# A change to a kernel

A Trainium2 kernel in raw Bass. Each change is traced through the code before it is run; then its result is given, and at the end why.

## The inputs

From the reference program:

~~~python
D_MODEL = 1024
BATCH = 1
SEQ = 512
DEPTH = 1
HEAD_DIM = 64
A_GROUPS = ((128, 1), (512, 4), (2048, 16))
A_HEADS = 4
B_Q_HEADS = 8
B_KV_HEADS = 2
B_GROUP = B_Q_HEADS // B_KV_HEADS
B_WINDOW = 128
C_HEADS = 4
X_HEADS = 4
MEM_LEN = 256
D_FF = -(-8 * D_MODEL // (3 * 256)) * 256
NUM_BUCKETS = 32
MAX_DISTANCE = 2048
BLOCK = 128
N_A_BIAS = len(A_GROUPS) * A_HEADS
N_BIAS_HEADS = N_A_BIAS + B_Q_HEADS
FGATE_BIAS = 3.0
NEG_INF = -1e30
LN_EPS = 1e-5
ALPHA = (2 * DEPTH) ** 0.25
BETA = (8 * DEPTH) ** -0.25
IN_SPLITS = (
    len(A_GROUPS) * A_HEADS * HEAD_DIM,
    len(A_GROUPS) * A_HEADS * HEAD_DIM,
    len(A_GROUPS) * A_HEADS * HEAD_DIM,
    B_Q_HEADS * HEAD_DIM,
    B_KV_HEADS * HEAD_DIM,
    B_KV_HEADS * HEAD_DIM,
    C_HEADS * HEAD_DIM,
    C_HEADS * HEAD_DIM,
    C_HEADS * HEAD_DIM,
    C_HEADS,
    3 * D_MODEL,
)
IN_WIDTH = sum(IN_SPLITS)
SPLIT_POINTS = [int(p) for p in np.cumsum(IN_SPLITS)[:-1]]
~~~

The reference program's inputs, by name, type and shape:

~~~text
x: float32 [1, 512, 1024]
mem: float32 [1, 256, 1024]
w_in: float32 [1, 1024, 6916]
b_in: float32 [1, 6916]
attn_sinks: float32 [1, 8]
w_branch_a: float32 [1, 256, 1024]
w_branch_b: float32 [1, 512, 1024]
w_branch_c: float32 [1, 256, 1024]
w_mix_out: float32 [1, 1024, 1024]
ln1_g: float32 [1, 1024]
ln1_b: float32 [1, 1024]
w_xq: float32 [1, 1024, 256]
w_xkv: float32 [1, 1024, 512]
w_xo: float32 [1, 256, 1024]
ln2_g: float32 [1, 1024]
ln2_b: float32 [1, 1024]
w_ffn_in: float32 [1, 1024, 5632]
w_ffn_out: float32 [1, 2816, 1024]
ln3_g: float32 [1, 1024]
ln3_b: float32 [1, 1024]
rel_bias: float32 [32, 20]
~~~

## The kernel

This version passes the check below. Parts that the changes do not touch are left out, as marked.

~~~python
from contextlib import ExitStack
import numpy as np
import concourse.bass as bass
from concourse import mybir
from concourse.alu_op_type import AluOpType as ALU
F32 = mybir.dt.float32
F32R = mybir.dt.float32r
BF16 = mybir.dt.bfloat16
ACT = mybir.ActivationFunctionType
P = 128
D = 1024
SEQ = 512
MEM = 256
DH = 64
KT = D // P
TT = SEQ // P
# ... lines 17 to 60 left out
T_QA, T_KA, T_KC, T_QB, T_N = 0, 6, 12, 16, 22
# ... lines 62 to 67 left out
PVBC = 18
PQB = 22
PG = 31
PM = 63
PKX = 71
PXQ = 73
PVX = 75
PXO = 77
PF = 79
PO = PF + 2 * (D_FF // P)
P_END = PO + D_FF // P
N_PAIR = D // 256
FF_T = D_FF // P
FF_PAIR = FF_T // 2
FRONT = ([("piece", 18), ("scores", 0), ("piece", 19), ("scores", 1), ("piece", 20), ("scores", 2), ("piece", 21),
          ("scores", 3), ("piece", 22), ("piece", 23), ("piece", 24), ("forward", 0), ("piece", 25), ("piece", 26),
          ("piece", 27), ("back", 0), ("piece", 28), ("piece", 29), ("piece", 30)])
# ... lines 85 to 90 stand in the diff
N_SELF = 12
N_GROUP_PAIRS = 22
C_AT = [0, 128, 384, 768]
C_SCORES_AT = [10, 12, 14, 16]
def band_groups(base):
    own = [base + band_at(t) + (P if t else 0) for t in range(TT)]
    prev = [None] + [base + band_at(t) for t in range(1, TT)]
    return [([own[0], prev[1], own[1], prev[2]], [(0, 0, 256, 0), (1, 256, 256, 128)]),
            ([own[2], prev[3], own[3]], [(2, 0, 256, 256), (3, 256, 128, 384)])]
def head_units(h):
    base = 2048 * h
    return ([("A0", h, 0, 0, 128, base), ("A0", h, 1, 128, 256, base + 128)],
            [("A0", h, 2, 0, 256, base + 384), ("A0", h, 3, 256, 256, base + 640)],
            [("A1", h, s, s * P, P, base + 896 + s * P) for s in range(TT)],
            [("A2", h, s, s * P, P, base + 1408 + s * P) for s in range(TT)])
def make_jobs():
    jobs = []
    for h in range(N_AH):
        base, pair, part = 2048 * h, h - h % 2, h % 2
        even, odd = head_units(pair), head_units(pair + 1)
        banks = [even[2 * part], odd[2 * part], even[2 * part + 1], odd[2 * part + 1]]
# ... lines 112 to 152 left out
def front_for_splitters():
    order, split = [], PVBC
    for i, (what, n) in enumerate(FRONT):
# ... lines 156 to 168 left out
def build_layer(nc, A, out):
# ... lines 170 to 176 left out
    bank_list = [(j, b) for j, (banks, _, _) in enumerate(JOBS) for b in range(len(banks))]
    bank_index = {jb: n for n, jb in enumerate(bank_list)}
# ... lines 179 to 184 left out
    for j, (_, groups, _) in enumerate(JOBS):
# ... lines 186 to 191 left out
    group_index = {jg: n for n, jg in enumerate(group_list)}
    acc_end, acc_of, acc_kind, acc_open = [], {}, [], {}
    for n, (j, g) in enumerate(group_list):
# ... lines 195 to 224 left out
    with ExitStack() as ctx:
        def sem(name):
            return ctx.enter_context(nc.semaphore(name))
# ... lines 228 to 233 left out
        xt_hi = sb("xt_hi", [P, KT, SEQ], F32R)
        xt_lo = sb("xt_lo", [P, KT, SEQ], F32R)
# ... lines 236 to 248 left out
        rstd = sb("rstd", [P, TT])
# ... lines 250 to 268 left out
        norm_part = sb("norm_part", [P, D])
# ... lines 270 to 305 left out
        with ExitStack() as keep:
            resid = sb("resid", [P, TT, D], F32, keep)
            gb = sb("gb", [P, 2, D], F32, keep)
# ... lines 309 to 312 left out
            with ExitStack() as st:
# ... lines 314 to 337 left out
                ox_hi = sb("ox_hi", [P, 2, SEQ], F32R, st)
                ox_lo = sb("ox_lo", [P, 2, SEQ], F32R, st)
# ... lines 340 to 342 left out
        ps = ctx.enter_context(nc.psum_tensor("ps", [P, 8, 512], F32))
        raw_in = [sem(f"raw_in{i}") for i in range(2)]
        first_in = sem("first_in")
        hi_done, lo_done, piece_done = sem("hi_done"), sem("lo_done"), sem("piece_done")
        x_in = [sem(f"x_in{t}") for t in range(TT)]
        mem_in, small_in, resid_in = sem("mem_in"), sem("small_in"), sem("resid_in")
        const_ready = sem("const_ready")
        turned, turn_hi, turn_lo = sem("turned"), sem("turn_hi"), sem("turn_lo")
        mem_turned, mem_hi, mem_lo = sem("mem_turned"), sem("mem_hi"), sem("mem_lo")
        seg_ps, seg_ready, seg_out, table_in = sem("seg_ps"), sem("seg_ready"), sem("seg_out"), sem("table_in")
        proj_out = sem("proj_out")
        score_ps = sem("score_ps")
        neg_ready, exp_done, rsum_ready = sem("neg_ready"), sem("exp_done"), sem("rsum_ready")
        prob_dve, prob_pool = sem("prob_dve"), sem("prob_pool")
        esink_done = sem("esink_done")
        pt_ps, pt_act, pt_dve, av_done = sem("pt_ps"), sem("pt_act"), sem("pt_dve"), sem("av_done")
        acc_act, acc_dve = sem("acc_act"), sem("acc_dve")
        recip_wide, recip_ps, recip_out = sem("recip_wide"), sem("recip_ps"), sem("recip_out")
        dve_step = sem("dve_step")
        pool_step = sem("pool_step")
        parts_ready, moved_ps, diff_ready, comb_exp = sem("parts_ready"), sem("moved_ps"), sem("diff_ready"), sem("comb_exp")
        fparts_ready, back_ps, factor_ready = sem("fparts_ready"), sem("back_ps"), sem("factor_ready")
        abs_ready, act_f, lparts_ready, cum_ps, cum_ready, cumt_ps, cumt_out = (
            sem("abs_ready"), sem("act_f"), sem("lparts_ready"), sem("cum_ps"), sem("cum_ready"), sem("cumt_ps"), sem("cumt_out"))
        o_hi_done, o_lo_done = sem("o_hi_done"), sem("o_lo_done")
        o_ab_hi, o_ab_lo = sem("o_ab_hi"), sem("o_ab_lo")
# ... lines 369 to 374 stand in the diff
        xm_done, ox_hi_done, oxl_done = sem("xm_done"), sem("ox_hi_done"), sem("oxl_done")
        silu_done, h_done = sem("silu_done"), sem("h_done")
        stored = sem("stored")
        def stat_col(kind, h, t):
            if kind == "X":
                return 48 + h * TT + t
            return {"B": 0, "C": 32}[kind] + h * TT + t
        POOL_SCALES = (1, 3)
        def prob_at(kind, at, cols):
            return (probx if kind == "X" else prob)[:, at // 2048, at % 2048:at % 2048 + cols]
        def scale_units(j):
            for kind, h, t, _, cols, at in JOBS[j][2]:
                if kind == "A0":
                    f = factor[:, t, 0, h:h + 1]
                else:
                    f = factor_s[:, 0 if kind == "A1" else 1, t, h:h + 1]
                yield prob_at(kind, at, cols), f
# ... lines 392 to 411 left out
        def acc_half(kind, h):
            i = (h + (kind in ("A1", "A2"))) % 2
            return slice(64 * i, 64 * i + 64)
# ... lines 415 to 421 left out
        def split_slot(p):
            for first, n, hi, lo in ((PM + 2, 4, x_hi, x_lo), (PKX, 2, k_hi, k_lo), (PXQ, 2, c_hi, c_lo), (PXO + 1, 1, k_hi, k_lo)):
                if first <= p < first + n:
                    return hi[:, p - first, :], lo[:, p - first, :]
            if p == PXO:
                return c_hi[:, 2, :], c_lo[:, 2, :]
            if PF + 2 <= p < PF + 4:
                return c_hi[:, PF + 3 - p, :], c_lo[:, PF + 3 - p, :]
            if PO + FF_T - N_TAIL <= p < PO + FF_T - 2:
                i = 2 * (p - (PO + FF_T - N_TAIL))
                return (x[:, i:i + 2, :].rearrange("p k c -> p (k c)") for x in (xt_hi, xt_lo))
            return w_hi[p % 2][:, :], w_lo[p % 2][:, :]
        def slot_spent(p):
# ... lines 435 to 440 left out
            if PXQ <= p < PVX or p == PXO:
                return PM + 8
            if PVX <= p < PXO:
                return p - 5
            if p == PXO + 1:
                return PKX + 1
            if PF <= p < PF + 2:
                return p - 3
            if PF + 2 <= p < PF + 4:
# ... lines 450 to 455 left out
        def raw_piece(p):
            hi, lo = split_slot(p)
# ... lines 458 to 468 left out
        def is_tile_piece(p):
            return PQA <= p < PVBC or PQB <= p < PM or PKX <= p < PVX or PF <= p < PO
# ... lines 471 to 478 left out
        def chunk_loads(c):
# ... lines 480 to 510 left out
            if p < PXO:
# ... lines 512 to 523 left out
        def _(sp):
# ... lines 525 to 530 left out
            def load(c):
                if c >= 2:
                    sp.wait_ge(lo_done, last_piece(c - 2) + 1)
                for dst, src in chunk_loads(c):
                    sp.dma_start(dst, src).then_inc(raw_in[c % 2], 16)
            load(1)
            for dst, src in ((b_rows[0:30, :], A["b_in"][0:1, 0:30 * P].rearrange("a (n p) -> (a n) p", p=P)),
# ... lines 538 to 543 left out
                sp.dma_start(dst, src).then_inc(small_in, 16)
# ... lines 545 to 561 left out
            for i in range(N_PAIR):
                for q in range(4):
                    sp.wait_ge(lo_done, i * 8 + (PG + 2 * q - 2))
# ... lines 565 to 571 left out
            for c in range(CM, CF):
                load(c)
                if c == CM:
                    sp.wait_ge(o_ab_lo, N_OUT_AB)
                    sp.wait_ge(o_lo_done, KT - N_OUT_AB)
                    sp.dma_start(resid[:, :, :], A["x"][0].rearrange("(t p) n -> p t n", p=P)).then_inc(resid_in, 16)
                    for i, w in enumerate(("ln1_g", "ln1_b")):
                        sp.dma_start(gb[:, i, :], A[w][0:1, :].to_broadcast([P, D])).then_inc(gb_in, 16)
            sp.wait_ge(norm_done, TT)
            for i, w in enumerate(("ln2_g", "ln2_b")):
                sp.dma_start(gb[:, i, :], A[w][0:1, :].to_broadcast([P, D])).then_inc(gb_in, 16)
            for i in range(FF_PAIR):
                for q in range(2):
                    sp.wait_ge(lo_done, i * 4 + (PF + 2 * q - 2))
# ... lines 586 to 588 left out
            sp.wait_ge(norm_done, 2 * TT)
            for i, w in enumerate(("ln3_g", "ln3_b")):
                sp.dma_start(gb[:, i, :], A[w][0:1, :].to_broadcast([P, D])).then_inc(gb_in, 16)
            for n in range(FF_PAIR):
                sp.wait_ge(lo_done, PO + 2 * n - 2)
                sp.dma_start(raw[n % 2][:, :].rearrange("p (k c) -> p k c", k=2),
                             w_f2[:, 2 * n:2 * n + 2, :]).then_inc(raw_in[n % 2], 16)
            for t in range(TT - 1):
                sp.wait_ge(norm_done, 2 * TT + t + 1)
                sp.dma_start(out[0, t * P:(t + 1) * P, :], resid[:, t, :]).then_inc(stored, 16)
            for c in range(2):
                sp.wait_ge(norm_done, 3 * TT + c)
                cols = slice(512 * c, 512 * c + 512)
                sp.dma_start(out[0, (TT - 1) * P:, cols], resid[:, TT - 1, cols]).then_inc(stored, 16)
            sp.wait_ge(stored, 16 * (TT + 1))
        @block.gpsimd
        def _(pool):
# ... lines 606 to 635 left out
            def scale_probs(j):
                for v, f in scale_units(j):
                    pool.tensor_scalar(v, v, f, None, ALU.mult).then_inc(prob_pool, 1)
# ... lines 639 to 673 left out
            for n in range(3 * TT):
# ... lines 675 to 679 left out
                pool.tensor_tensor(rstd[:, t:t + 1], var[:, t:t + 1], half[:, 0:1], ALU.pow).then_inc(rstd_done, 1)
        @block.scalar
        def _(act):
# ... lines 683 to 692 left out
            def turn_drain(n, count):
                t, hf = n // 2, n % 2
                act.wait_ge(turned, count + 1)
                act.copy(xt_hi[:, 4 * hf:4 * hf + 4, t * P:(t + 1) * P],
                         ps[:, 2 * t + hf, :].rearrange("p (k c) -> p k c", k=4)).then_inc(turn_hi, 1)
            def exps(j, b):
                units = JOBS[j][0][b]
                first = bank_units_end[(j, b)] - len(units)
                for u, (kind, h, t, _, cols, at) in enumerate(units):
# ... lines 702 to 713 left out
            def pt_drain(n):
                if pt_count(n)[0] is pt_act:
# ... lines 716 to 734 left out
            def cross_hi(u):
                cols = slice(256 * (u % 2), 256 * (u % 2) + 256)
                act.wait_ge(xm_done, u + 1)
                act.copy(ox_hi[:, u // 2, cols], xm[:, cols]).then_inc(ox_hi_done, 1)
# ... lines 739 to 752 left out
            for what, n in front_for_splitters():
# ... lines 754 to 756 left out
                elif what == "scores":
# ... lines 758 to 761 left out
                elif what == "piece":
# ... lines 763 to 767 left out
                elif what == "forward":
# ... lines 769 to 790 left out
            def gate_iteration(i, last, first=False):
                for q in range(8):
# ... lines 793 to 796 left out
                    elif not (first and q == 0):
# ... lines 798 to 822 left out
            def square(n):
                t = n % TT
                act.wait_ge(mean_done, n + 1)
                act.activation(squares[:, :], resid[:, t, :], ACT.Square, bias=neg_mean[:, t:t + 1],
# ... lines 827 to 829 left out
            def turn_tile(k, t):
                for hf in range(2):
                    turn_drain(2 * t + hf, 2 * TT * k + 2 * t + hf)
# ... lines 833 to 835 left out
            turn_tile(1, 0)
            square(2)
            turn_tile(1, 1)
            turn_tile(1, 2)
# ... lines 840 to 844 left out
            turn_tile(1, 3)
            split(PXO)
            split(PXO + 1)
# ... lines 848 to 851 left out
            split(PF)
# ... lines 853 to 855 left out
            split(PF + 1)
# ... lines 857 to 863 left out
            turn_tile(2, 0)
            turn_tile(2, 1)
            square(TT + 2)
            split(PF + 2)
            split(PF + 3)
            square(TT + 3)
            turn_tile(2, 2)
            turn_tile(2, 3)
            F_BASE = [arrive_at[CF - 2], arrive_at[CF - 1]]
            def ffn_split(i, q, wrap):
                p = PF + q
# ... lines 875 to 879 left out
            def ffn_iteration(i, first=False, last=False):
                for q in range(4):
                    if last and q == 3:
                        split(PO)
                    elif not (first and q < 3):
                        ffn_split(i, (q + 1) % 4, (q + 1) // 4)
                    if q < 2:
                        act.wait_ge(piece_done, i * 4 + (PF + q + 1))
# ... lines 888 to 899 left out
        def _(dve):
# ... lines 901 to 907 left out
            def rest_of(p):
                dve.wait_ge(hi_done, p + 1)
                src, hi, lo = raw_piece(p)
                dve.tensor_tensor(lo, src, f32(hi), ALU.subtract).then_inc(lo_done, 1)
            def turn_drain(n, count):
                t, hf = n // 2, n % 2
                dve.wait_ge(turn_hi, count + 1)
                at = (slice(None), slice(4 * hf, 4 * hf + 4), slice(t * P, (t + 1) * P))
                dve.tensor_tensor(xt_lo[at], ps[:, 2 * t + hf, :].rearrange("p (k c) -> p k c", k=4),
                                  f32(xt_hi[at]), ALU.subtract).then_inc(turn_lo, 1)
            def split3(dst, src, tmp):
                link(dve.tensor_copy(dst[:, 0, :], src))
                link(dve.tensor_tensor(tmp, src, dst[:, 0, :], ALU.subtract))
                link(dve.tensor_copy(dst[:, 1, :], tmp))
                link(dve.tensor_tensor(tmp, tmp, dst[:, 1, :], ALU.subtract))
                return dve.tensor_copy(dst[:, 2, :], tmp)
            def strided(bank):
                return ps[:, bank, :].rearrange("p (i s) -> p s i", s=4)
            def drain_piece(p):
                if p == PV0 + 1:
                    dve.wait_ge(piece_done, p + 1)
                    for b in range(2):
                        dve.tensor_tensor(va[:, 2 * b:2 * b + 2, 0:256], ps[:, b, :].rearrange("p (t c) -> p t c", t=2),
                                          bv[:, 0:256].unsqueeze(1).broadcast_to([P, 2, 256]), ALU.add).then_inc(proj_out, 1)
                elif p == PV12 + 3:
                    dve.wait_ge(piece_done, p + 1)
                    for t in range(TT):
                        dve.tensor_tensor(va[:, t, 256:768], ps[:, 2 + t, :], bv[:, 256:768], ALU.add).then_inc(proj_out, 1)
                elif PQA <= p < PVBC:
# ... lines 937 to 939 left out
                    if n < 6:
                        if n % 6 < 2:
                            dst, src = qk[:, n, :], ps[:, bank, :]
                        else:
                            dst, src = qk[:, n, :].rearrange("p (s i) -> p s i", s=4), strided(bank)
                        dve.tensor_scalar(dst, src, bias_t[:, n:n + 1], SCALE, ALU.add, ALU.mult).then_inc(proj_out, 1)
                    else:
                        dst, src = qk[:, T_KA + n - 6, :], ps[:, bank, :]
                        if n % 6 >= 2:
                            dst, src = dst.rearrange("p (s i) -> p s i", s=4), strided(bank)
                        dve.tensor_scalar(dst, src, bias_t[:, n:n + 1], None, ALU.add).then_inc(proj_out, 1)
                elif p == PVBC + 3:
                    dve.wait_ge(piece_done, p + 1)
                    for t in (3, 0, 1, 2):
                        dve.tensor_tensor(vbc[:, t, :], ps[:, 4 + t, 0:VBC_N], bv[:, 768:768 + VBC_N], ALU.add).then_inc(proj_out, 1)
                    dve.wait_ge(proj_out, 18 + 4)
                    dve.scalar_tensor_tensor(out=fl[:, 0, :, :], in0=vbc[:, :, 384:388], scalar=-1.0,
                                             in1=vbc[:, :, 384:388], op0=ALU.mult, op1=ALU.min).then_inc(abs_ready, 1)
                elif PQB <= p < PG:
# ... lines 959 to 961 left out
                    if n == 4:
                        dve.wait_ge(score_ps, bank_index[(N_AH - 1, 3)] + 1)
                        for kv in range(2):
                            for hf in range(2):
                                ins = dve.tensor_scalar(qk[64 * hf:64 * hf + 64, T_KB + kv, :], ps[64 * kv:64 * kv + 64, bank, :],
                                                        bias_t[64 * kv:64 * kv + 64, 22:23], None, ALU.add)
                        ins.then_inc(proj_out, 1)
                    elif n < 7:
                        tile, col = (T_QB + n, 18 + n) if n < 4 else (T_QC + n - 5, 24 + n - 5)
                        dve.tensor_scalar(qk[:, tile, :], ps[:, bank, :], bias_t[:, col:col + 1], SCALE,
                                          ALU.add, ALU.mult).then_inc(proj_out, 1)
                    else:
                        dve.tensor_scalar(qk[:, T_KC + n - 7, :], ps[:, bank, :], bias_t[:, 26 + n - 7:27 + n - 7], None,
                                          ALU.add).then_inc(proj_out, 1)
            def scores_out(j, banks=None):
                for b in banks or range(len(JOBS[j][0])):
# ... lines 978 to 980 left out
                    for kind, h, t, c0, cols, at in units:
                        dst = prob_at(kind, at, cols)
# ... lines 983 to 985 left out
                        elif kind == "A1":
                            bias, nm = tab4[:, h, :], stat_a[:, t, 1, 0, h:h + 1]
                        elif kind == "A2":
                            bias, nm = tab16[:, h, :], stat_a[:, t, 2, 0, h:h + 1]
                        else:
# ... lines 991 to 994 left out
                            elif kind == "C":
# ... lines 996 to 998 left out
                        dve.tensor_tensor_reduce(dst, ps[:, bank, c0:c0 + cols], bias, -1.0, start, ALU.add, ALU.min,
                                                 nm).then_inc(neg_ready, 1)
            def sums_out(j):
# ... lines 1002 to 1004 left out
                v = slice(c, c + 2 * TT)
                dve.wait_ge(exp_done, exps_of(j))
                if kind == "B":
                    dve.wait_ge(esink_done, h0 + 2)
                    link(dve.tensor_tensor(psum_[:, v], psum_[:, v], esink[:, v], ALU.add))
                dve.reciprocal(rsum[:, v], psum_[:, v]).then_inc(rsum_ready, 1)
            def scale_probs(j, part=slice(0, None)):
                for v, f in list(scale_units(j))[part]:
                    dve.tensor_scalar(v, v, f, None, ALU.mult).then_inc(prob_dve, 1)
            def pt_drain(n):
                if pt_count(n)[0] is pt_dve:
# ... lines 1016 to 1021 left out
            def cross_out(u):
                cols = slice(256 * (u % 2), 256 * (u % 2) + 256)
# ... lines 1024 to 1028 left out
                dve.tensor_tensor(xm[:, cols], ps[:, acc_bank(FIRST_X + u), cols], xr[:, cols], ALU.mult).then_inc(xm_done, 1)
            def cross_lo(u):
                cols = slice(256 * (u % 2), 256 * (u % 2) + 256)
                dve.wait_ge(ox_hi_done, u + 1)
                dve.tensor_tensor(ox_lo[:, u // 2, cols], xm[:, cols], f32(ox_hi[:, u // 2, cols]), ALU.subtract).then_inc(oxl_done, 1)
            def out_drain(k):
# ... lines 1035 to 1037 left out
                if kind == "A0":
                    dve.wait_ge(acc_act, k + 1)
                    half_ = slice(64 * (h % 2), 64 * (h % 2) + 64)
                    o = qk[half_, h // 2, :].rearrange("p (i s) -> p i s", s=4)
                    dve.tensor_tensor(o, ps[acc_half("A1", h), bank, :].rearrange("p (s i) -> p i s", s=4), o,
                                      ALU.add).then_inc(acc_dve, 1)
                else:
                    dve.wait_ge(recip_out, k - N_AH + 1)
                    tile = {"B": T_QB, "C": T_QC}[kind] + h // 2
                    dve.tensor_tensor(qk[:, tile, :], ps[:, bank, :], qk[:, T_RECIP + k % 2, :], ALU.mult).then_inc(acc_dve, 1)
# ... lines 1048 to 1051 left out
            def small_tables():
                dve.wait_ge(seg_ps, 3)
                dve.tensor_copy(bias_t[:, :], ps[:, 6, 448:502]).then_inc(seg_ready, 1)
                dve.tensor_tensor(seg_row[:, 0:SEG_CUT], ps[0:N_BIAS, 7, 0:SEG_CUT], seg_mask[:, 0:SEG_CUT], ALU.add).then_inc(seg_ready, 1)
                dve.tensor_tensor(seg_row[:, SEG_CUT:SEG_N], ps[0:N_BIAS, 6, 0:SEG_N - SEG_CUT], seg_mask[:, SEG_CUT:SEG_N],
                                  ALU.add).then_inc(seg_ready, 1)
                link(dve.tensor_scalar(neg_sink[:, :], sink[:, :], -1.0, None, ALU.mult))
                dve.wait_ge(seg_ready, 1)
            for p in range(0, 18):
# ... lines 1061 to 1066 left out
                if p == PQA + 3:
                    for n in range(4):
                        m, hf = n // 2, n % 2
                        dve.wait_ge(mem_hi, n + 1)
                        at = (slice(None), slice(4 * hf, 4 * hf + 4), slice(m * P, (m + 1) * P))
# ... lines 1072 to 1074 left out
            for what, n in front_for_splitters():
                if what == "split":
                    rest_of(n)
                elif what == "scores":
                    scores_out(n)
                elif what == "piece":
# ... lines 1081 to 1095 left out
                elif what == "forward":
                    dve.wait_ge(cum_ps, 1)
                    link(dve.tensor_copy(cum3[:, :, :, :].rearrange("p t c h -> p (t c h)"), ps[:, 1, 0:48]))
                    link(dve.tensor_tensor(cum[:, :, :], cum3[:, :, 0, :], cum3[:, :, 1, :], ALU.add))
                    link(dve.tensor_tensor(cum[:, :, :], cum[:, :, :], cum3[:, :, 2, :], ALU.add))
# ... lines 1101 to 1111 left out
                    link(dve.tensor_tensor(nat[:, :, 1:3, :], mvw[:, :, :, 0, :], mvw[:, :, :, 1, :], ALU.add))
                    link(dve.tensor_tensor(nat[:, :, 1:3, :], nat[:, :, 1:3, :], mvw[:, :, :, 2, :], ALU.add))
# ... lines 1114 to 1119 left out
                    link(dve.tensor_tensor(comb_z[:, :, :, :], comb_e[:, :, :, :], stat_nat[:, :, :, 1, :], ALU.mult))
                    link(dve.tensor_tensor(comb_min[:, :, :], comb_z[:, :, 0, :], comb_z[:, :, 1, :], ALU.add))
                    link(dve.tensor_tensor(comb_min[:, :, :], comb_min[:, :, :], comb_z[:, :, 2, :], ALU.add))
                    link(dve.reciprocal(comb_min[:, :, :], comb_min[:, :, :]))
                    link(dve.tensor_tensor(factor[:, :, :, :], comb_e[:, :, :, :],
                                           comb_min[:, :, :].unsqueeze(2).broadcast_to([P, TT, N_G, N_AH]), ALU.mult))
# ... lines 1126 to 1128 left out
                elif what == "back":
# ... lines 1130 to 1136 left out
                    for g in range(2):
                        link(dve.tensor_tensor(factor_s[:, g, :, :], msw[:, g, :, 0, :], msw[:, g, :, 1, :], ALU.add))
                        dve.tensor_tensor(factor_s[:, g, :, :], factor_s[:, g, :, :], msw[:, g, :, 2, :], ALU.add).then_inc(factor_ready, 1)
# ... lines 1140 to 1144 left out
            for i in range(N_GROUP_PAIRS):
# ... lines 1146 to 1149 left out
                if i < 2:
                    scale_probs(2, slice(6 * i, 6 * i + 6))
# ... lines 1152 to 1161 left out
            def gate_rest(i, q, wrap):
# ... lines 1163 to 1167 left out
                dve.tensor_tensor(w_lo[s][:, :].rearrange("p (k c) -> p k c", k=KT), v,
                                  f32(w_hi[s][:, :]).rearrange("p (k c) -> p k c", k=KT), ALU.subtract).then_inc(lo_done, 1)
            MERGE_STEPS = 6
            def gate_iteration(i, last):
                for q in range(8):
                    if 0 < q < 7:
                        gate_rest(i, q + 1, 0)
                    if q >= 6:
# ... lines 1176 to 1185 left out
                        dve.tensor_tensor(mt[:, 0, :], ps[:, banks[0], :], sg[:, b, :], ALU.mult).then_inc(merge_step, 1)
                        dve.tensor_tensor(mt[:, 1, :], ps[:, banks[1], :], sg[:, 2 + b, :], ALU.mult).then_inc(merge_step, 1)
# ... lines 1188 to 1191 left out
                        dve.tensor_tensor(mt[:, 2, :], ps[:, banks[2], :], sg[:, 4 + b, :], ALU.mult).then_inc(
                            merged_even if b == 0 else merged_odd, 1)
                        dve.wait_ge(merge_step, step(2))
                        dve.tensor_tensor(mt[:, 0, :], mt[:, 0, :], mt[:, 1, :], ALU.add).then_inc(merge_step, 1)
                        dve.wait_ge(merge_step, step(3))
                        dve.wait_ge(merged_even if b == 0 else merged_odd, i + 1)
                        dve.tensor_tensor(mt[:, 0, :], mt[:, 0, :], mt[:, 2, :], ALU.add).then_inc(merge_step, 1)
# ... lines 1199 to 1206 left out
            def norm_sums(n, halves=(0, 1)):
# ... lines 1208 to 1210 left out
                for c in halves:
                    if (t, c) == (TT - 1, 1):
                        dve.wait_ge(piece_done, (PM + KT, PXO + 2, P_END)[n // TT])
                    else:
                        dve.wait_ge(rows_done, (2 * TT - 1) * (n // TT) + 2 * t + c + 1)
                    v = resid[:, t, c * 512:(c + 1) * 512]
                    dve.scalar_tensor_tensor(out=v, in0=v, scalar=ALPHA, in1=ps[:, 2 * t + c, :], op0=ALU.mult, op1=ALU.add,
                                             accum_out=row_sum[:, t, c:c + 1]).then_inc(y_done, 1)
                if halves[-1] == 0:
                    return
                dve.wait_ge(y_done, 2 * n + 2)
                dve.tensor_scalar(neg_mean[:, t:t + 1], row_sum[:, t, 0:1], row_sum[:, t, 1:2], -1.0 / D, ALU.add,
                                  ALU.mult).then_inc(mean_done, 1)
            def norm_last(n):
                t = n % TT
                link(dve.scalar_tensor_tensor(out=sa[:, :, :].rearrange("p a c -> p (a c)"), in0=resid[:, t, :],
                                              scalar=neg_mean[:, t:t + 1], in1=gb[:, 0, :], op0=ALU.add, op1=ALU.mult))
                dve.wait_ge(sq_done, n + 1)
                dve.wait_ge(rstd_done, n + 1)
                for c in range(2):
                    cols = slice(512 * c, 512 * c + 512)
                    dve.scalar_tensor_tensor(out=resid[:, t, cols], in0=sa[:, c, :], scalar=rstd[:, t:t + 1], in1=gb[:, 1, cols],
                                             op0=ALU.mult, op1=ALU.add).then_inc(norm_done, 1)
            def norm_gamma(n):
                t = n % TT
                if t == 0:
                    dve.wait_ge(gb_in, 32 * (n // TT + 1))
                dve.wait_ge(mean_done, n + 1)
                if n:
                    dve.wait_ge(norm_done, n)
                link(dve.scalar_tensor_tensor(out=norm_part[:, :], in0=resid[:, t, :], scalar=neg_mean[:, t:t + 1], in1=gb[:, 0, :],
                                              op0=ALU.add, op1=ALU.mult))
            def norm_end(n):
# ... lines 1244 to 1251 stand in the diff
            def turn_tile(k, t):
                for hf in range(2):
                    turn_drain(2 * t + hf, 2 * TT * k + 2 * t + hf)
            for p in range(PM + 2, PKX + 2):
                rest_of(p)
            def memory_key_out(n):
                dve.wait_ge(piece_done, PKX + n + 1)
                dve.tensor_copy(kx[:, n, :], ps[:, n, 0:MEM]).then_inc(memkv_out, 1)
            def query_out(half_t, n):
                if half_t == 0:
                    dve.wait_ge(xq_ps, n + 1)
                else:
                    dve.wait_ge(piece_done, PXQ + n + 1)
                dve.tensor_scalar(qx[:, n, 256 * half_t:256 * half_t + 256], ps[:, 4 + n, 0:256], SCALE, None,
                                  ALU.mult).then_inc(xq_out, 1)
            def cross_sums(pair):
                c = stat_col("X", 2 * pair, 0)
# ... lines 1269 to 1276 left out
            turn_tile(1, 0)
            norm_sums(2)
            norm_out(2)
            turn_tile(1, 1)
            norm_sums(3, (0,))
            turn_tile(1, 2)
# ... lines 1283 to 1286 left out
            turn_tile(1, 3)
# ... lines 1288 to 1293 left out
            rest_of(PXO)
            query_out(1, 0)
            rest_of(PXO + 1)
# ... lines 1297 to 1306 left out
            cross_sums(1)
            pt_drain(gx + 2)
            pt_drain(gx + 3)
            rest_of(PF)
            cross_out(0)
            cross_out(1)
            cross_lo(0)
            cross_lo(1)
            rest_of(PF + 1)
            cross_out(2)
            cross_out(3)
            cross_lo(2)
            cross_lo(3)
            norm_sums(TT)
            norm_gamma(TT)
            norm_sums(TT + 1)
            norm_end(TT)
# ... lines 1324 to 1331 stand in the diff
            rest_of(PF + 2)
            norm_gamma(TT + 3)
            norm_end(TT + 3)
            rest_of(PF + 3)
            turn_tile(2, 2)
            turn_tile(2, 3)
            def ffn_rest(i, q, wrap):
                p = PF + q
                slot, s = (q // 2) % 2, p % 2
                dve.wait_ge(hi_done, (i + wrap) * 4 + (p + 1))
                v = raw[slot][:, :].rearrange("p (k c) -> p k c", k=KT)[:, :, (q % 2) * P:(q % 2 + 1) * P]
                dve.tensor_tensor(w_lo[s][:, :].rearrange("p (k c) -> p k c", k=KT), v,
                                  f32(w_hi[s][:, :]).rearrange("p (k c) -> p k c", k=KT), ALU.subtract).then_inc(lo_done, 1)
            def ffn_iteration(i, first=False, last=False):
                for q in range(4):
                    if last and q == 3:
                        rest_of(PO)
                    elif not (first and q < 3):
                        ffn_rest(i, (q + 1) % 4, (q + 1) // 4)
                    if q >= 2:
                        b = q - 2
                        dve.wait_ge(piece_done, i * 4 + (PF + q + 1))
# ... lines 1354 to 1360 left out
                        dve.tensor_tensor(ht[:, :], ps[:, 2 + b, :], sa[:, b, :], ALU.mult).then_inc(ffn_step, 1)
# ... lines 1362 to 1379 left out
        def _(pe):
            def mm3(dst, a_hi, a_lo, b_hi, b_lo, start, stop):
                pe.matmul(dst, a_hi, b_hi, start=start, stop=False)
                pe.matmul(dst, a_lo, b_hi, start=False, stop=False)
                return pe.matmul(dst, a_hi, b_lo, start=False, stop=stop)
            def tile_piece(p, bank, a_hi=xt_hi, a_lo=xt_lo, cols=slice(0, SEQ), at=0, signal=True, ks=range(KT)):
                wh, wl = (w.rearrange("p (k c) -> p k c", k=KT) for w in split_slot(p))
                n = cols.stop - cols.start
                for k in ks:
                    ins = mm3(ps[:, bank, at:at + n], wh[:, k, :], wl[:, k, :], a_hi[:, k, cols], a_lo[:, k, cols],
                              k == 0, k == KT - 1)
                if signal:
# ... lines 1392 to 1397 left out
            def v_piece(p, k0, nk, cols, place, pick, x_hi=xt_hi, x_lo=xt_lo, tiles=TT):
# ... lines 1399 to 1407 left out
            def turn(src, t, bank):
                for hf in range(2):
                    for k in range(4):
                        ins = pe.transpose(ps[:, bank + hf, k * P:(k + 1) * P], src[:, t, (4 * hf + k) * P:(4 * hf + k + 1) * P],
                                           ident[:, :])
                    yield ins
            pe.wait_ge(const_ready, 1)
            def piece_zero(t):
                pe.wait_ge(turn_lo, 2 * t + 2)
                return v_piece_two(pe, 0, w_hi, w_lo, xt_hi, xt_lo, ps, 0, (t,), lambda t: (t // 2, 256 * (t % 2)), mm3, natural)
            def turn_x(t):
                pe.wait_ge(x_in[t], 16)
                for ins in turn(x_nat, t, 2 * t):
                    ins.then_inc(turned, 1)
# ... lines 1422 to 1428 left out
            pe.wait_ge(lo_done, 1)
# ... lines 1430 to 1435 left out
            for p in range(PV0 + 1, PV12):
                pe.wait_ge(lo_done, p + 1)
                v_piece_two(pe, p, w_hi, w_lo, xt_hi, xt_lo, ps, 4 * p, range(TT), lambda t: (t // 2, 256 * (t % 2)), mm3, natural).then_inc(piece_done, 1)
# ... lines 1439 to 1443 left out
            for p in range(PV12, PQA):
                pe.wait_ge(lo_done, p + 1)
                v_piece(p, 2 * (p - PV12), 2, 512, lambda t: (2 + t, 0, 0, 0), residue)
            for p in range(PQA, PVBC):
                n = p - PQA
                pe.wait_ge(lo_done, p + 1)
                if n == 0:
                    pe.wait_ge(seg_ready, 3)
                elif n == 2:
                    pe.wait_ge(proj_out, 2)
                elif n >= 4:
                    pe.wait_ge(proj_out, 6 + n - 3)
                tile_piece(p, (6, 7, 0, 1)[n % 4])
                if n == 3:
                    pe.wait_ge(mem_in, 16)
                    pe.wait_ge(proj_out, 6)
                    for m in range(2):
                        for ins in turn(mem_nat, m, 2 + 2 * m):
                            ins.then_inc(mem_turned, 1)
            def operands(kind, h, t):
                rows = slice(t * P, (t + 1) * P)
                band = slice(max(t - 1, 0) * P, (t + 1) * P)
                half_ = slice(64 * (h % 2), 64 * (h % 2) + 64)
# ... lines 1467 to 1476 left out
            def key_gates(h, n):
                half_ = slice(64 * (h % 2), 64 * (h % 2) + 64)
# ... lines 1479 to 1512 left out
            def turn_probs(n):
# ... lines 1514 to 1517 left out
                elif j >= N_AH:
# ... lines 1519 to 1524 left out
                for c, at in enumerate(offs):
                    ins = pe.transpose(ps[:, turn_bank(n), c * P:(c + 1) * P], prob_at(kind, at, P), ident[:, :])
                ins.then_inc(pt_ps, 1)
            def turn_recip(k):
                pe.wait_ge(recip_wide, k - N_AH + 1)
                pe.wait_ge(acc_dve, k)
                for t in range(TT):
                    cols = slice(t * P, (t + 1) * P)
# ... lines 1533 to 1539 left out
            def times_v(n):
                work = []
                for i in (n, n + 1):
# ... lines 1543 to 1550 left out
                    work.append([(ps[acc_half(kind, h), acc_bank(m), q0:q0 + cols], v_tile(kind, h, kb),
                                  turned_probs(i)[:, c0:c0 + cols], first and x == 0, last and x == len(products) - 1)
                                 for x, (kb, c0, cols, q0) in enumerate(products)])
                a, b = work
                for x in range(max(len(a), len(b))):
                    for one in (a, b):
                        y = x - max(len(a), len(b)) + len(one)
                        if y >= 0:
                            dst, lhs, rhs, start, stop = one[y]
                            ins = pe.matmul(dst, lhs, rhs, start=start, stop=stop, skip_group_check=True)
                            if y == len(one) - 1:
                                ins.then_inc(av_done, 1)
            for what, n in FRONT:
# ... lines 1564 to 1567 left out
                elif what == "piece":
# ... lines 1569 to 1571 left out
                    pe.wait_ge(lo_done, p + 1)
# ... lines 1573 to 1578 left out
                elif what == "forward":
# ... lines 1580 to 1622 left out
            for i in range(N_GROUP_PAIRS):
                if 2 * i + 2 == group_index[(N_SELF - 2, 0)]:
                    pe.wait_ge(lo_done, PG + 1)
                    pe.wait_ge(neg_ready, bank_units_end[(N_SELF - 1, 0)])
                    tile_piece(PG, 0, signal=False, ks=range(GATE_AHEAD))
# ... lines 1628 to 1637 left out
            def gate_iteration(i, first=False):
                for q in range(6):
# ... lines 1640 to 1645 left out
                    pe.wait_ge(lo_done, i * 8 + (p + 1))
# ... lines 1647 to 1650 left out
                    tile_piece(p, q, ks=range(GATE_AHEAD if first and q == 0 else 0, KT))
                for b in range(2):
                    p = PG + 6 + b
                    pe.wait_ge(lo_done, i * 8 + (p + 1))
# ... lines 1655 to 1667 left out
            def rows_part(p, k, t, n, a_hi, a_lo, start, stop):
                w_h, w_l = split_slot(p)
                cols = slice(n * 512, (n + 1) * 512)
                rows = slice(t * P, (t + 1) * P)
                return mm3(ps[:, 2 * t + n, :], a_hi[:, k, rows], a_lo[:, k, rows], w_h[:, cols], w_l[:, cols], start, stop)
            def rows_tail(p0, n_k, n_tail, t, a_hi, a_lo, ready=None, halves=(0, 1), part=slice(0, None)):
                ks = range(n_k - n_tail, n_k)[part]
                if t == 0:
                    for k in ks:
                        pe.wait_ge(lo_done, p0 + k + 1)
                        if ready:
                            ready(k)
                        for n in range(2):
                            ins = rows_part(p0 + k, k, t, n, a_hi, a_lo, k == 0, k == n_k - 1)
                            if k == n_k - 1:
                                ins.then_inc(rows_done, 1)
                    return
                for n in halves:
                    for k in ks:
                        ins = rows_part(p0 + k, k, t, n, a_hi, a_lo, k == 0, k == n_k - 1)
                        if t == TT - 1 and n == 1:
                            ins.then_inc(piece_done, 1)
                    if ks[-1] == n_k - 1 and (t < TT - 1 or n == 0):
                        ins.then_inc(rows_done, 1)
            def turn_tile(k, t):
                pe.wait_ge(norm_done, TT * (k - 1) + t + 1)
# ... lines 1694 to 1699 stand in the diff
                    pe.wait_ge(sig_done, N_PAIR * 6)
                    pe.wait_ge(merged_even, N_PAIR)
                else:
                    pe.wait_ge(merged_odd, N_PAIR)
                for k in range(2):
                    pe.wait_ge(lo_done, PM + k + 1)
                    for t in pair:
                        for n in range(2):
                            ins = rows_part(PM + k, k, t, n, m_hi, m_lo, k == 0, False)
                    if pair[0] == 0:
                        ins.then_inc(piece_done, 1)
            rows_tail(PM, KT, N_TAIL, 0, m_hi, m_lo, lambda k: pe.wait_ge(merge_step, 6 * (k + 1)))
            rows_tail(PM, KT, N_TAIL, 1, m_hi, m_lo)
            turn_tile(1, 0)
            rows_tail(PM, KT, N_TAIL, 2, m_hi, m_lo)
            turn_tile(1, 1)
            rows_tail(PM, KT, N_TAIL, 3, m_hi, m_lo, halves=(0,))
            rows_tail(PM, KT, N_TAIL, 3, m_hi, m_lo, halves=(1,), part=slice(0, 2))
            turn_tile(1, 2)
            rows_tail(PM, KT, N_TAIL, 3, m_hi, m_lo, halves=(1,), part=slice(2, None))
            pe.wait_ge(mem_lo, 4)
            pe.wait_ge(turn_lo, 2 * TT + 2)
            for n in range(2):
                pe.wait_ge(lo_done, PKX + n + 1)
                tile_piece(PKX + n, n, memt_hi, memt_lo, slice(0, MEM))
            turn_tile(1, 3)
            def query(half_t, n, ks=slice(0, KT)):
                pe.wait_ge(lo_done, PXQ + n + 1)
                c_h, c_l = (x.rearrange("p (k c) -> p k c", k=KT) for x in split_slot(PXQ + n))
                cols = slice(256 * half_t, 256 * half_t + 256)
                for k in range(KT)[ks]:
                    ins = mm3(ps[:, 4 + n, 0:256], c_h[:, k, :], c_l[:, k, :], xt_hi[:, k, cols], xt_lo[:, k, cols], k == 0, k == KT - 1)
                if ks.stop == KT:
                    ins.then_inc(xq_ps if half_t == 0 else piece_done, 1)
            def memory_values(n, part=range(4)):
                pe.wait_ge(lo_done, PVX + n + 1)
                ins = v_piece_two(pe, PVX + n, w_hi, w_lo, memt_hi, memt_lo, ps, 4 * n, range(2), lambda t: (2, 256 * t), mm3,
                                  natural, part)
                if part[-1] == 3:
                    ins.then_inc(piece_done, 1)
            gx = groups_before[N_SELF]
            pe.wait_ge(turn_lo, 2 * TT + 6)
            query(0, 0)
            query(0, 1)
            pe.wait_ge(turn_lo, 2 * TT + 8)
# ... lines 1745 to 1747 left out
            query(1, 1, slice(0, 4))
# ... lines 1749 to 1751 left out
            query(1, 1, slice(4, KT))
# ... lines 1753 to 1764 left out
            pe.wait_ge(neg_ready, units_before[N_JOB])
            turn_probs(gx + 4)
            turn_probs(gx + 5)
            pe.wait_ge(*pt_count(gx + 1))
            turn_probs(gx + 6)
            turn_probs(gx + 7)
            times_v(gx)
            times_v(gx + 2)
            pe.wait_ge(*pt_count(gx + 5))
            turn_cross_recip(1)
            times_v(gx + 4)
            times_v(gx + 6)
            pe.wait_ge(oxl_done, 1)
            for t in range(2):
                rows_tail(PXO, 2, 2, t, ox_hi, ox_lo, part=slice(0, 1))
            pe.wait_ge(oxl_done, 3)
            for t in range(2):
# ... lines 1782 to 1799 stand in the diff
                wh, wl = (w[p % 2][:, :].rearrange("p (k c) -> p k c", k=KT) for w in (w_hi, w_lo))
                for k in range(KT):
                    ins = mm3(ps[:, q, :], wh[:, k, :], wl[:, k, :], xt_hi[:, k, :], xt_lo[:, k, :], k == 0, k == KT - 1)
                ins.then_inc(piece_done, 1)
            with pe.Fori(1, FF_PAIR) as i:
                for q in range(4):
                    if q == 0:
                        pe.wait_ge(silu_done, i * 2)
                    if q == 2:
                        pe.wait_ge(h_done, i * 2)
                    ffn_piece(i, q)
            for k in range(FF_T - N_TAIL):
                pe.wait_ge(lo_done, PO + k + 1)
                pe.wait_ge(h_done, k + 1)
                for t in MIX_ORDER:
                    if k == 0 and t < 2:
                        pe.wait_ge(h_done, FF_T - 1 + t)
# ... lines 1817 to 1819 left out
            for t in range(TT):
                rows_tail(PO, FF_T, N_TAIL, t, h_hi, h_lo, lambda k: pe.wait_ge(h_done, k + 1))
def v_piece_two(pe, p, w_hi, w_lo, x_hi, x_lo, ps, k0, tiles, place, mm3, pick, part=range(4)):
    wh, wl = (w[p % 2][:, :].rearrange("p (k c) -> p k c", k=4) for w in (w_hi, w_lo))
    for kk in part:
        k = k0 + kk
        for t in tiles:
            bank, c0 = place(t)
            a_hi, a_lo = pick(x_hi, k, t), pick(x_lo, k, t)
            dst = ps[:, bank, c0:c0 + 256]
            first = k == 0 and c0 == 0
            pe.matmul(dst, a_hi, wh[:, kk, :], start=first, stop=False, skip_group_check=True)
            pe.matmul(dst, a_lo, wh[:, kk, :], start=False, stop=False, skip_group_check=True)
            ins = pe.matmul(dst, a_hi, wl[:, kk, :], start=False, stop=(k == KT - 1), skip_group_check=True)
# ... lines 1834 to 1848 left out
~~~

## The check

Each version is built for the chip and then run in the instruction-level simulator with its race detector on. The run must end, and the outputs must be finite and agree with the reference within bounds. A version can fail by a data race, a semaphore race, a deadlock, NaN or inf, wrong values, a read of memory that it has not written, or a refusal by the build. The simulator fills memory that was never written with NaN and refuses most reads of bytes that still belong to an earlier tile.

## Change 1, to the kernel above

~~~diff
--- before.py
+++ after.py
@@ -85,6 +85,7 @@
 AMID_SCORES = 24
 GATE_AHEAD = 2
 MIX_ORDER = [2, 3, 0, 1]
+BY_HALVES = (TT, TT + 1)
 N_TAIL = 6
 def band_at(t):
     return 0 if t == 0 else P + (t - 1) * 256
@@ -369,6 +370,7 @@
         sig_done, merged_even, merged_odd = sem("sig_done"), sem("merged_even"), sem("merged_odd")
         merge_step, ffn_step = sem("merge_step"), sem("ffn_step")
         var_done = sem("var_done")
+        half_norm = sem("half_norm")
         rows_done, y_done, mean_done, sq_done, rstd_done, norm_done, gb_in = (
             sem("rows_done"), sem("y_done"), sem("mean_done"), sem("sq_done"), sem("rstd_done"), sem("norm_done"), sem("gb_in"))
         memkv_out, xq_ps, xq_out, zero_ready = sem("memkv_out"), sem("xq_ps"), sem("xq_out"), sem("zero_ready")
@@ -1244,8 +1246,14 @@
                 t = n % TT
                 dve.wait_ge(sq_done, n + 1)
                 dve.wait_ge(rstd_done, n + 1)
-                dve.scalar_tensor_tensor(out=resid[:, t, :], in0=norm_part[:, :], scalar=rstd[:, t:t + 1], in1=gb[:, 1, :],
-                                         op0=ALU.mult, op1=ALU.add).then_inc(norm_done, 1)
+                if n not in BY_HALVES:
+                    dve.scalar_tensor_tensor(out=resid[:, t, :], in0=norm_part[:, :], scalar=rstd[:, t:t + 1], in1=gb[:, 1, :],
+                                             op0=ALU.mult, op1=ALU.add).then_inc(norm_done, 1)
+                    return
+                for c, signal in enumerate((half_norm, norm_done)):
+                    cols = slice(512 * c, 512 * c + 512)
+                    dve.scalar_tensor_tensor(out=resid[:, t, cols], in0=norm_part[:, cols], scalar=rstd[:, t:t + 1],
+                                             in1=gb[:, 1, cols], op0=ALU.mult, op1=ALU.add).then_inc(signal, 1)
             def norm_out(n):
                 norm_gamma(n)
                 norm_end(n)
@@ -1324,8 +1332,8 @@
             norm_gamma(TT + 1)
             norm_end(TT + 1)
             turn_tile(2, 0)
+            turn_tile(2, 1)
             norm_sums(TT + 2)
-            turn_tile(2, 1)
             norm_gamma(TT + 2)
             norm_sums(TT + 3)
             norm_end(TT + 2)
@@ -1694,6 +1702,13 @@
                 pe.wait_ge(y_done, 2 * (TT * (k - 1) + t + 1))
                 for ins in turn(resid, t, 2 * t):
                     ins.then_inc(turned, 1)
+            def turn_tile_halves(t):
+                pe.wait_ge(y_done, 2 * (TT + t + 1))
+                halves = turn(resid, t, 2 * t)
+                pe.wait_ge(half_norm, t + 1)
+                next(halves).then_inc(turned, 1)
+                pe.wait_ge(norm_done, TT + t + 1)
+                next(halves).then_inc(turned, 1)
             pe.wait_ge(merge_step, 12)
             for pair in ((2, 3), (0, 1)):
                 if pair[0] == 2:
@@ -1782,18 +1797,42 @@
                 rows_tail(PXO, 2, 2, t, ox_hi, ox_lo, part=slice(1, 2))
             pe.wait_ge(oxl_done, 4)
             rows_tail(PXO, 2, 2, 2, ox_hi, ox_lo)
-            turn_tile(2, 0)
-            rows_tail(PXO, 2, 2, 3, ox_hi, ox_lo)
-            turn_tile(2, 1)
+            rows_tail(PXO, 2, 2, 3, ox_hi, ox_lo, halves=(0,), part=slice(0, 1))
+            turn_tile_halves(0)
+            rows_tail(PXO, 2, 2, 3, ox_hi, ox_lo, halves=(0,), part=slice(1, 2))
+            rows_tail(PXO, 2, 2, 3, ox_hi, ox_lo, halves=(1,))
+            turn_tile_halves(1)
+            def first_half(q, x, ks):
+                c_h, c_l = (w.rearrange("p (k c) -> p k c", k=KT) for w in split_slot(PF + q))
+                dst = ps[:, q, 0:256]
+                for k in ks:
+                    if x is xt_hi:
+                        pe.matmul(dst, c_h[:, k, :], xt_hi[:, k, 0:256], start=k == 0, stop=False)
+                        pe.matmul(dst, c_l[:, k, :], xt_hi[:, k, 0:256], start=False, stop=False)
+                    else:
+                        pe.matmul(dst, c_h[:, k, :], xt_lo[:, k, 0:256], start=False, stop=k == KT - 1)
+            for q in range(2):
+                pe.wait_ge(lo_done, PF + q + 1)
+                pe.wait_ge(turn_lo, 4 * TT + q + 1)
+                pe.wait_ge(turn_hi, 4 * TT + 3)
+                first_half(q, xt_hi, range(4))
+                pe.wait_ge(turn_hi, 4 * TT + 4)
+                first_half(q, xt_hi, range(4, KT))
+            pe.wait_ge(turn_lo, 4 * TT + 4)
+            for q in range(2):
+                first_half(q, xt_lo, range(KT))
+            turn_tile(2, 2)
             for half_t in range(2):
                 pe.wait_ge(turn_lo, 4 * TT + 4 * (half_t + 1))
                 for q in range(4):
+                    if half_t == 0 and q < 2:
+                        continue
                     pe.wait_ge(lo_done, PF + q + 1)
                     ins = tile_piece(PF + q, q, cols=slice(256 * half_t, 256 * half_t + 256), at=256 * half_t, signal=False)
                     if half_t == 1:
                         ins.then_inc(piece_done, 1)
-                    elif q in (1, 2):
-                        turn_tile(2, q + 1)
+                    elif q == 2:
+                        turn_tile(2, 3)
             def ffn_piece(i, q):
                 p = PF + q
                 pe.wait_ge(lo_done, i * 4 + (p + 1))
~~~

### Trace

1. Inventory.
- Constants: `BY_HALVES = (TT, TT + 1)` = (4, 5).
- Semaphores: `half_norm` is added.
- `norm_end`: for n = 4 and 5, the write of `resid[:, t, :]` becomes two 512-column writes, signalling `half_norm` and then `norm_done`.
- DVE order: `turn_tile(2, 1)` moves ahead of `norm_sums(TT + 2)`.
- PE: `turn_tile_halves(t)` is added (banks 2t and 2t+1; `y_done`, `half_norm`, `norm_done`, `turned`).
- PE: the row tail of tile 3 (banks 6, 7) is cut into three calls around the turns. `first_half` computes PF and PF+1, columns 0:256, into banks 0 and 1. `turn_tile(2, 2)` and `turn_tile(2, 3)` are placed anew, and q = 0, 1 are skipped for `half_t == 0`.

2. Counts of `norm_end`. For n=4, t=0: columns 0:512 take `half_norm` to 1, and columns 512:1024 take `norm_done` to 5. For n=5, t=1: `half_norm` 2, `norm_done` 6. For n=6 the old path gives 7. Each tile therefore still adds one to `norm_done`, so `norm_gamma(5)` (`wait_ge(norm_done, 5)`) and `wait_ge(norm_done, 2 * TT)` keep their meaning. Operands are [128,512] fp32 SBUF slices with a [P,1] scalar, the same form as in `norm_last`.

3. Can `norm_gamma(5)` overwrite `norm_part` while half 0 of n=4 still reads it? DVE waits only for `norm_done` 5, which half 1 raises. The Trainium skill's VectorE page says that a held-back next operation starts after the pipe drains, and its TensorE page calls the DVE queue strict FIFO. Half 1, issued behind half 0, has completed, so half 0's reads are over. The passing code has four `tensor_scalar` writes of `qk` signalled by the last alone (`ins.then_inc(proj_out, 1)`), so its detector accepts a later DVE completion as covering earlier ones. `norm_part` itself is written through `link`, which stands before both halves.

4. Does the PE read the right half of `resid`? `turn` is a generator: its body starts at the first `next`. With hf=0 it reads column blocks k = 0..3, columns 0..511, after `wait_ge(half_norm, t + 1)`. With hf=1 it reads 512..1023 after `wait_ge(norm_done, TT + t + 1)`, i.e. 5 or 6. The DVE may write 512:1024 while PE reads 0:512; the bytes are disjoint. Each `half_norm` value has one possible producer, so no other increment can satisfy either wait.

5. Banks for the turns. t=0 writes banks 0 and 1 after `y_done` 10, when `norm_sums(4)` has read both. t=1 writes banks 2 and 3 after `y_done` 12. While ACT drains bank 0, PE writes bank 1, so they do not collide. `turned` goes 17, 18, 19, 20, and ACT's `turn_drain` waits for those numbers in that order.

6. The cut row tail of tile 3. First call: n=0, ks=[0], bank 6, start true, stop false; `ks[-1] == n_k - 1` is false, so no increment. Second: ks=[1], stop true, `rows_done` + 1 = 14. Third: n=1, ks=[0,1], bank 7, two `piece_done` increments, reaching PXO+2. This agrees with `norm_sums(7)`: 7 + 6 + 0 + 1 = 14 for c=0, and `piece_done` PXO+2 for c=1. Between calls the open group sits in bank 6 while turns write banks 0 and 1, so no `first_mm` touches it.

7. Does the DVE move make a cycle? DVE now waits for `turn_hi` 19 and 20 before `norm_sums(6)`. ACT runs `turn_tile(2, 0)`, `turn_tile(2, 1)`, then `square(TT + 2)`, so it needs nothing of n=6 before supplying 20. ACT needs `turned` 19, 20, from `turn_tile_halves(1)`, which needs `norm_done` 6 and `y_done` 12. DVE has issued `norm_end(5)` before either turn. Its inputs are rows of tiles 0 and 1 and the squares and rstd of 5; ACT lines 857 to 863 are left out, but their order relative to these inputs is unchanged by the diff. The tile 3 tails on PE need only weights and `ox`, already waited for. The chain runs forward.

8. `first_half`, weights and banks. `split_slot(79)` gives `w[1]`, `split_slot(80)` gives `w[0]`; `lo_done` PF+1 and PF+2 come from `rest_of(PF)` and `rest_of(PF + 1)`, both earlier on DVE. For q=0, bank 0 is overwritten after `turn_lo` 17. That count is the DVE drain of tile 0, hf 0, and it itself followed ACT's read through `turn_hi` 17. For q=1, bank 1 waits for `turn_lo` 18, the drain of hf 1. Meanwhile DVE may read bank 1, 2 or 3 and ACT bank 3 while PE writes bank 0, and DVE bank 2 or 3 while PE writes bank 1. No shared bank arises.

9. `first_half`, moving operand. Columns 0:256 need tiles 0 and 1. `turn_hi` 19 covers tile 0 both halves and tile 1 hf 0, so k 0..3 is written; `range(4)` reads exactly that. `turn_hi` 20 covers k 4..7, and `range(4, KT)` follows. `turn_lo` 20 covers all of `xt_lo` columns 0:256. Would a count of 19 include anything else? Memory turns use `mem_hi`, and k=2 starts from `2 * TT * k` = 16, so no.

10. Accumulation. Bank 0: `c_h*xt_hi` at k=0 with start, then `c_l*xt_hi`, through k=7; later `c_h*xt_lo` k=0..7, stop at 7. These are the same three products as `mm3`, summed in another order. Between them only bank 1 is started, so the bits in bank 0 stay set. Later `tile_piece(PF + q, q, at=256)` clears the bank's bits at start, but the first 256 columns are then complete, and the PSUM page says data is kept. The fp32r operand kinds and N=256 match the old ones.

11. The remainder. `turn_tile(2, 2)` waits for `norm_done` 7 and `y_done` 14; DVE reaches `norm_end(6)` after `norm_sums(7)`, whose rows were issued in step 6. ACT meanwhile does `square(6)`, the splits of PF+2 and PF+3, then `square(7)`, needing no new turn. In the loop q=2 writes bank 2, free since `turn_lo` 20. `turn_tile(2, 3)` then waits for `norm_done` 8, which comes after `rest_of(PF + 2)`, the piece that q=2 also needed. q=3 needs `rest_of(PF + 3)`, which stands before DVE's `turn_tile(2, 2)`. `half_t` 1 waits for `turn_lo` 24 and gives four `piece_done`, so PF and PF+1 are not counted twice. Their `w` slots are reused only on a count raised here.

12. Could ACT's drains of tiles 2 and 3 disturb `first_half`? They write columns 256:512 of `xt_hi`; PE reads 0:256. One further semaphore adds no SBUF bytes, and the printed list is below the 256 on the core, of which some are reserved.

13. Weighing. No count, bank or half came out wrong, and every new wait has an earlier producer. The riskiest new access is `first_half` reading `xt_hi` k 0..3 while tile 1's second half is still draining; `pe.wait_ge(turn_hi, 4 * TT + 3)` closes it, with `turn_lo` 17 + q closing the bank. What remains is the detector's view of half 0's `norm_part` read and the omitted lines. The forecast is a pass.

Verdict before the run: it passes the check (chance of passing: 90 in 100).

### Result

The version passed the check. It also gave the right result on a Trainium2 chip.

## Why change 1 passed

A near version failed with a data race:

~~~text
PsumBankConflict: PSUM bank conflict (core 0): PE WRITE(ps) and the earlier DVE READ(ps) both use PSUM bank 0, partitions 0-31, and nothing orders them: the earlier instruction is DVE instruction #587 and engine PE is only synchronized with DVE instructions through #586.
Prior Instruction I-2297 : DVE TensorTensor wait:S[turn_hi]>=17 out=[dt.float32r@xt_lo_set:[[4096, 128], [512, 4], [1, 128]]] in=[dt.float32@ps_set:[[4096, 128], [1, 512]], dt.float32@xt_hi_set:[[4096, 128], [512, 4], [1, 128]]] op=AluOpType.subtract  update:S[turn_lo]++1
[cut]
~~~

From that version to this one:

~~~diff
--- before.py
+++ after.py
@@ -1814,4 +1814,5 @@
             for q in range(2):
                 pe.wait_ge(lo_done, PF + q + 1)
+                pe.wait_ge(turn_lo, 4 * TT + q + 1)
                 pe.wait_ge(turn_hi, 4 * TT + 3)
                 first_half(q, xt_hi, range(4))
~~~

The easiest place to break is the first matmul of `first_half` for q = 0. It writes `ps[:, 0, 0:256]`, the bank that `turn_tile_halves(0)` filled and that two engines drain. ACT's copy raises `turn_hi`. DVE's subtract reads the same bank afterwards and raises `turn_lo`.

`pe.wait_ge(turn_hi, 4 * TT + 3)` needs 19 ACT drains, so it orders PE behind ACT's reads of banks 0, 1 and 2. It says nothing of DVE. Besides it the near version had only the wait for `lo_done`, which an earlier DVE instruction raises. Its message names DVE #587, which waits for `turn_hi` 17, reads `ps` over 512 columns and raises `turn_lo`. PE was synchronized only through #586, likely the last half of `norm_end(TT + 1)`, whose `norm_done` PE awaits.

The added `pe.wait_ge(turn_lo, 4 * TT + q + 1)` asks for 17 before bank 0 and 18 before bank 1. These are exactly the DVE drains of those banks. The deciding rule is in the message (same bank and partitions, nothing orders the pair), and the PSUM page agrees: a TensorE write beside a VectorE read of one bank and quadrant is a collision.

The operand is safe too. `turn_hi` 19 covers k 0 to 3 for tiles 0 and 1, 20 covers the rest, and `turn_lo` 20 precedes the `xt_lo` products.

The trace in hindsight. The forecast was right. Step 8 decided it: it paired `turn_lo` 17 with bank 0 and 18 with bank 1, and saw that ACT's reads come earlier through `turn_hi` 17. Step 9 closed the operand halves. Step 13 ranks the `xt_hi` read first and the bank second, while the near run shows the bank wait to be the line that matters; both were closed. The pass settles, for this simulator, step 13's remaining doubt about half 0's `norm_part` read; the message's "only synchronized with DVE instructions through #586" fits step 3's view that a later DVE signal covers earlier instructions. Step 7 rested in part on ACT lines left out, and step 12 on the printed semaphore list. The chip result was also right.

To carry over. When a matmul is moved forward into a PSUM bank that two engines drain, check that PE waits for the last reader's count for that bank (here `turn_lo`), not only for the count that makes the matmul's operand ready (here `turn_hi`).
